# A change to a kernel

A Trainium2 kernel in raw Bass. Each change is traced through the code before it is run; then its result is given, and at the end why.

## The inputs

From the reference program:

~~~python
D_MODEL = 1024
BATCH = 1
SEQ = 512
DEPTH = 1
DEC_BATCH = 8
DEC_SEQ = 1
PAST_LEN = 2048
PAGE_SIZE = 128
NSA_HEADS = 8
NSA_KV_HEADS = 2
NSA_HD = 64
NSA_GROUP = NSA_HEADS // NSA_KV_HEADS
NSA_SCALE = NSA_HD ** -0.5
CMP_BLOCK = 32
CMP_STRIDE = 16
CMP_HID = 128
SEL_BLOCK = 64
SEL_TOP = 16
WINDOW = 512
SEL_Q_BLOCK = 64
WIN_Q_BLOCK = 128
FORCE_SCORE = 1e9
GDN_HEADS = 4
GDN_DK = 128
GDN_DV = 128
CONV_W = 4
GDN_CHUNK = 64
MEM_TOKENS = 256
MEM_HEADS = 4
MEM_HD = 128
MEM_SCALE = MEM_HD ** -0.5
D_FF = 4 * D_MODEL
ROPE_THETA = 10000.0
EPS = 1e-6
Q_NSA = NSA_HEADS * NSA_HD
KV_NSA = NSA_KV_HEADS * NSA_HD
GDN_QK = GDN_HEADS * GDN_DK
GDN_V = GDN_HEADS * GDN_DV
CONV_DIM = 2 * GDN_QK + GDN_V
MEM_Q = MEM_HEADS * MEM_HD
N_BRANCH = 3
IN_SPLITS = (Q_NSA, 6 * KV_NSA, 3 * NSA_HEADS, CONV_DIM, GDN_HEADS, GDN_HEADS, GDN_V, MEM_Q, N_BRANCH * D_MODEL)
IN_DIM = sum(IN_SPLITS)
kernel_name = 'hybrid_nsa_gdn_memory_decoder_step'
~~~

The reference program's inputs, by name, type and shape:

~~~text
x_prompt: float32 [1, 512, 1024]
x_sample: float32 [8, 1, 1024]
cache_cmp_kv: float32 [160, 128, 2, 2, 64]
cache_sel_kv: float32 [160, 128, 2, 2, 64]
cache_win_kv: float32 [8, 512, 2, 2, 64]
state_gdn: float32 [8, 4, 128, 128]
state_gdn_conv: float32 [8, 3, 1536]
cache_mem_kv: float32 [8, 256, 2, 4, 128]
page_table: int32 [8, 16]
mem_prompt: float32 [1, 256, 1024]
g_mix: float32 [1024]
w_in: float32 [1024, 6944]
nsa_q_norm: float32 [64]
nsa_k_norm: float32 [3, 64]
cmp_pe: float32 [2, 32, 64]
cmp_w1: float32 [2, 2048, 128]
cmp_w2: float32 [2, 128, 64]
gdn_conv_w: float32 [4, 1536]
gdn_A_log: float32 [4]
gdn_dt_bias: float32 [4]
gdn_o_norm: float32 [128]
g_mem: float32 [1024]
w_mem_kv: float32 [1024, 1024]
mem_q_norm: float32 [128]
mem_k_norm: float32 [128]
w_br_nsa: float32 [512, 1024]
w_br_gdn: float32 [512, 1024]
w_br_mem: float32 [512, 1024]
w_out: float32 [1024, 1024]
g_ffn: float32 [1024]
w_ff1: float32 [1024, 4096]
w_ff2: float32 [4096, 1024]
~~~

## The kernel

This version passes the check below. Parts that the changes do not touch are left out, as marked.

~~~python
from contextlib import ExitStack
import numpy as np
import concourse.bass as bass
from concourse import mybir
F32 = mybir.dt.float32
I32 = mybir.dt.int32
F32R = mybir.dt.float32r
ALU = mybir.AluOpType
ACT = mybir.ActivationFunctionType
AX = mybir.AxisListType.X
P = 128
DM = 1024
SEQ = 512
NB = 8
NT = SEQ + NB
TT = SEQ // P
HALF = NT // 2
WCOLS = 256
WM = WCOLS // P
KC = DM // P
# ... lines 21 to 23 left out
NH, NG, HD = 8, 2, 64
HPG = NH // NG
CB, CS = 32, 16
# ... lines 27 to 30 left out
GH, GD = 4, 128
MT, MH, MD = 256, 4, 128
CONV = 3 * GH * GD
CC = CONV // P
# ... lines 35 to 38 left out
C_Q, C_KV, C_GN, C_GDN, C_B, C_A, C_Z, C_QM, C_GB, C_END = (
# ... lines 40 to 45 left out
def rows(t):
    return P if t < TT else NB
def shape_constants():
    parts = {}
# ... lines 50 to 62 left out
    parts["cmpok"] = cm.reshape(P, -1) * 1.0
    parts["cmpbias"] = np.where(cm, 0.0, NEG).reshape(P, -1)
    half = HD // 2
    inv = np.float32(10000.0) ** (-np.arange(half, dtype=np.float32) / np.float32(half))
    posr = np.concatenate([pos, np.full((P, 1), PAST)], 1).astype(np.float32)
    ang = (posr[:, :, None] * inv[None, None, :]).astype(np.float32)
# ... lines 69 to 74 stand in the diff
    i, j = (r % PAGES * 8 + r // PAGES)[:, None], np.arange(NSEL)[None, :]
    parts["cmp2sel"] = ((i * CS < (j + 1) * 64) & (i * CS + CB > j * 64)) * 1.0
    parts["pagesel"] = (r[:, None] % PAGES == r[None, :] // (P // PAGES)) * 1.0
    parts["seqrow"] = (r[:, None] // PAGES == np.arange(NB)[None, :]) * 1.0
    parts["piece"] = (r % (P // PAGES))[:, None] * 1.0
    parts["seqmask"] = np.concatenate([np.arange(NB)[None, :] == 4 * a + r[:, None] // 32 for a in range(NB // 4)], 1) * 1.0
    at, off = {}, 0
    for k, v in parts.items():
        at[k] = (off, v.shape[1])
        off += v.shape[1]
    return np.concatenate([np.asarray(v, np.float32) for v in parts.values()], 1), at
# ... lines 86 to 96 left out
    def inc(self, ins, k=1):
# ... lines 98 to 100 left out
class Chain(Count):
    def __init__(self, sem, eng):
        super().__init__(sem)
        self.eng = eng
    def step(self, ins):
        self.inc(ins)
        self.eng.wait_ge(self.sem, self.n)
class Steps:
# ... lines 109 to 114 left out
    def wait(self, eng, name, t):
        if t >= 0:
            eng.wait_ge(self.sem, t * len(self.names) + self.names.index(name) + 1)
class Kernel:
    def __init__(self, nc, I, O, CONST):
        self.nc, self.I, self.O = nc, I, O
        self.stack = ExitStack()
        self.const_dram, self.const_at = CONST
    def sb_high(self, name, shape):
        n, at = -(-int(np.prod(shape[1:])) // 8) * 8, self.words // 8 * 8
# ... lines 125 to 131 left out
    def sb(self, name, shape):
        n, at = -(-int(np.prod(shape[1:])) // 8) * 8, 0
        for a, b in sorted(self.taken.values()):
            if at + n <= a:
                break
            at = max(at, b)
        assert at + n <= self.words and name not in self.taken, (name, at, n, self.taken)
        self.taken[name] = (at, at + n)
        return self.view(name, shape, F32)
    def view(self, name, shape, dtype):
        self.tensors += 1
        t = self.nc.alloc_sbuf_tensor_at(f"{name}_{self.tensors}", shape, dtype, offset=self.base + 4 * self.taken[name][0])
        return t[tuple(slice(0, n) for n in shape)]
# ... lines 145 to 148 left out
    def free(self, *names):
        for n in names:
            del self.taken[n]
    def sem(self, name):
        return self.stack.enter_context(self.nc.semaphore(name))
# ... lines 154 to 168 left out
    def C(self, name, a=None, b=None):
        off, n = self.const_at[name]
        a, b = a or 0, n if b is None else b
        return self.consts[:, off + a:off + b]
    def build(self):
        nc = self.nc
        with self.stack:
# ... lines 176 to 180 left out
            self.ps = self.stack.enter_context(nc.psum_tensor("ps", [P, 8, 512], F32))
# ... lines 182 to 184 left out
            self.w_high, self.w_split = self.sem("w_high"), self.sem("w_split")
            self.x_split = Count(self.sem("x_split"))
            self.issued, self.splits, self.loaded_at = 0, 0, []
            self.acc = self.sem("acc")
# ... lines 189 to 200 left out
        self.wh = [self.sbr(f"wh{i}", [P, KC, WCOLS]) for i in range(2)]
# ... lines 202 to 204 left out
    def load_tile(self, sp, srcs, chunks=KC):
        n, at = self.issued, 0
        if n >= 2:
            sp.wait_ge(self.w_split, n - 1)
# ... lines 209 to 218 left out
    def split_tile(self, dve, width=WCOLS, chunks=KC):
        n = self.splits
        dve.wait_ge(self.w_loaded[n % 2], self.loaded_at[n])
        if n >= 2:
            dve.wait_ge(self.acc, self.tile_end[n - 2])
        cut = lambda x: x[n % 2][:, 0:chunks, 0:width]
        self.high_low(dve, cut(self.wt), cut(self.wh), cut(self.wl), self.w_high, n + 1).then_inc(self.w_split, 1)
        self.splits += 1
    def tile_ready(self, pe):
        n = self.tiles
        pe.wait_ge(self.w_split, n + 1)
# ... lines 230 to 233 left out
        ins = self.high_low(dve, x, high, low, self.x_split.sem, self.x_split.n)
# ... lines 235 to 244 left out
    def stage_compress(self):
        nc, I, ps = self.nc, self.I, self.ps
# ... lines 247 to 258 left out
        raw = [self.view(n, [P, CS, 2, P], F32) for n in ("wt0", "raw1")]
        self.uT = self.sb("uT", [P, KC, NT])
# ... lines 261 to 264 left out
        self.uH, self.uL = self.sbr("uH", [P, KC, NT]), self.sbr("uT", [P, KC, NT])
# ... lines 266 to 276 left out
        n_square, n_mean, n_root, n_rstd, n_scaled, n_turned, n_kept = (
            self.local_sem("n_" + x) for x in ("square", "mean", "root", "rstd", "scaled", "turned", "kept"))
# ... lines 279 to 281 left out
        S = self.sem
        vec_loaded, const_loaded, w1_loaded, pt_loaded = S("vec_loaded"), S("const_loaded"), S("w1_loaded"), S("pt_loaded")
        chunk_in = [S("chunk_in0"), S("chunk_in1")]
        turned, kept = S("k_turned"), [S("k_kept0"), S("k_kept1")]
# ... lines 286 to 292 left out
        with nc.Block() as block:
# ... lines 294 to 325 left out
            def _(pe):
# ... lines 327 to 330 left out
                pe.transpose(ps[:, 7, 0:104], vrow[:, :], self.C("ident")[0:104, 0:104]).then_inc(gains_turned, 1)
                def turn(c, k):
# ... lines 333 to 336 left out
                    if u >= 4:
                        pe.wait_ge(kept[0], u - 3)
                        pe.wait_ge(kept[1], u - 3)
# ... lines 340 to 378 left out
                for c in range(NCH):
                    for k in range(2):
                        pe.wait_ge(kept[k], BANKS * min(c + 2, NCH))
# ... lines 382 to 403 left out
            def keep(eng, copy, c, k, g):
                v, j = k // (J // 2), k % (J // 2) * 2
                u = c * BANKS + k
                eng.wait_ge(turned, u + 1)
                if c >= 4:
                    eng.wait_ge(self.hid_ready, 2 * (c - 2))
                for e in range(2):
                    ins = copy(slot(c)[e * HD:(e + 1) * HD, v, j:j + 2, g], ps[g * HD:(g + 1) * HD, u % 4, :].rearrange("p (j e n) -> p e j n", j=2, e=2)[:, e])
                ins.then_inc(kept[g], 1)
# ... lines 413 to 449 left out
            def _(dve):
# ... lines 451 to 455 left out
                dve.tensor_scalar(ptS[:, :], self.C("seqrow"), ptF[:, :], None, ALU.mult).then_inc(counted, 1)
                dve.wait_ge(gains_turned, 1)
                dve.tensor_scalar(self.sel_rows[:, :], ps[:, 7, 104:104 + NB], float(P // PAGES), self.C("piece"), ALU.mult, ALU.add).then_inc(sel_numbered, 1)
# ... lines 459 to 513 left out
        self.wh = [self.sbr(f"wh{i}", [P, KC, WCOLS]) for i in range(2)]
    def norm_stage_setup(self, tag):
        n = dict(ss=self.sb("ss", [P, 8]), xn=[self.sb(f"xn{i}", [P, DM]) for i in range(2)],
                 junk=self.sb("nj", [P, DM]),
                 squares=self.sem("squares" + tag), mean=self.sem("mean" + tag), root=self.sem("root" + tag),
                 rstd=self.sem("rstd" + tag), scaled=self.sem("scaled" + tag), turned=self.sem("turned" + tag), kept=self.sem("kept" + tag))
        self.n = n
        return n
    def norm_act(self, act, srcs, waits):
        n = self.n
        for i, (src, R, _, _) in enumerate(srcs):
# ... lines 525 to 533 left out
    def norm_dve(self, dve, srcs, parts):
        n, ps = self.n, self.ps
        dve.memset(n["ss"][:, :], 1.0).then_inc(n["mean"], 1)
        dve.wait_ge(n["squares"], len(srcs))
# ... lines 538 to 541 left out
        for i in range(len(srcs) + 1):
# ... lines 543 to 547 left out
            if i:
                _, R, dst, g = srcs[i - 1]
                for h in range(2):
                    dve.wait_ge(n["turned"], 2 * (i - 1) + h + 1)
                    b = (2 * (i - 1) + h) % 4
                    dve.tensor_tensor(dst[:, 4 * h:4 * h + 4, :], ps[:, b, :].rearrange("p (c t) -> p c t", c=4)[:, :, 0:R],
                                      self.gcol[:, g + 4 * h:g + 4 * h + 4].unsqueeze(2).broadcast_to([P, 4, R]), ALU.mult).then_inc(n["kept"], 1)
                dve.wait_ge(n["kept"], 2 * i)
                self.split_acts(dve, dst, *parts[i - 1])
    def norm_pe(self, pe, srcs):
        n, ps = self.n, self.ps
        for i, (_, R, _, _) in enumerate(srcs):
            pe.wait_ge(n["scaled"], i + 1)
            for h in range(2):
                u = 2 * i + h
                if u >= 4:
                    pe.wait_ge(n["kept"], u - 3)
# ... lines 565 to 568 left out
    def load_in_place(self, sp, srcs, slot, after):
        n, at = self.issued, 0
        sp.wait_ge(self.w_split, n - 1)
        if after is not None:
            sp.wait_ge(self.acc, self.tile_end[after])
# ... lines 574 to 578 left out
    def stage_inputs(self):
        nc, I, O, ps, W = self.nc, self.I, self.O, self.ps, WCOLS
        w_in, ident = I["w_in"], self.C("ident")
        self.mem_kv = mem_kv = self.sb("mem_kv", [P, 2, 2 * MH * MD])
        self.proj = proj = self.sb("proj", [P, TT + 1, TOKCOLS])
# ... lines 584 to 588 left out
        tiles, units, last_of, end_of = [], [], {}, {}
        U, M = (self.uH, self.uL), (self.memH, self.memL)
        NK = 3 * NG
        for k in range(2 * MH * MD // W):
            tiles.append([I["w_mem_kv"][:, W * k:W * k + W]])
            for t in range(2):
                units.append((len(tiles) - 1, "mem", t, W, W * k))
        last_of["mem"] = len(units) - 1
        def token_tiles(name, parts):
# ... lines 598 to 606 stand in the diff
        for k in range(CONV // W):
            tiles.append([w_in[:, C_GDN + W * k:C_GDN + W * k + W]])
            for m in range(WM):
                for e in range(2):
                    units.append((len(tiles) - 1, "column", (WM * k + m, m), HALF, e * HALF))
            last_of["conv", k] = len(units) - 1
        token_tiles("z", [([w_in[:, a:a + W]], tok_col(a)) for a in range(C_Z, C_QM, W)])
        NT_, NU = len(tiles), len(units)
# ... lines 615 to 621 stand in the diff
            self.tile_end.append(u0 + 1 + ends[n])
        self.units += NU
        for n in range(2, NT_):
# ... lines 625 to 634 stand in the diff
        self.knT = self.sb_high("knT", [P, 2, NB])
        scratch = self.sb("scratch", [P, 2560])
        sq, rot = scratch[:, 0:1024].rearrange("p (s n) -> p s n", s=2), scratch[:, 1024:1536]
        qbd = scratch[0:NB, 1536:2560].rearrange("p (h d) -> p h d", d=P)
        buf, newc, taps = scratch[0:3 * NB, 0:CONV], scratch[0:3 + NB, 0:CONV], scratch[:, 1536:2560].rearrange("p (s t) -> p s t", s=2)
        NS = NH + NK + MH
        ss = self.sb("ssq", [P, TT + 3, NS])
        self.beta, self.g = self.sb("beta", [P, TT + 1, GH]), self.sb("g", [P, TT + 1, GH])
        bufT, tmp, cs = self.sb("bufT", [P, CC, 3 * NB]), self.sb("ctmp", [P, 2, CC, NB]), self.sb("csum", [P, CC, NB])
        tmp2, nega = self.sb("gtmp", [P, 3, (TT + 1) * GH]), self.sb("nega", [P, GH])
        self.u_dram = [nc.dram_tensor("scratch_u" + x, (P, KC, NT), F32, kind="Internal").ap() for x in ("high", "low")]
        S = self.local_sem
# ... lines 647 to 657 stand in the diff
        base = {"mem": end("mem") + 0.5, "q": end("q") + 0.5, "m": end("m") + 0.5, "k": end("k") + 0.5}
        width = {"mem": 2.2, "q": 5.2, "m": 2.4, "k": 4.2}
        key_square = lambda g, t: base[g] + 1.3 * t
        key_root = lambda g: base[g] + 1.3 * row_tiles[g] + 0.6
        key_tile = lambda g, t: key_root(g) + 3.0 + width[g] * t
        key_side = lambda g, t: key_tile(g, t + 1) + 0.8
        key_conv = [max(end(("conv", 2 * i + 1)) + 1.0, key_tile("k", TT + 1) + 3.0 + 17.0 * i) for i in range(3)]
        key_new = end(("conv", 5)) + 2.0
        def evicted(eng, u):
            for e, engine in enumerate((True, False)):
# ... lines 668 to 673 stand in the diff
                return mem_kv[:, t, 0:MH * MD].rearrange("p (h d) -> p h d", d=MD), R
            if g == "q":
                return proj[0:R, t, 0:NH * HD].rearrange("p (h d) -> p h d", d=HD), R
            if g == "m":
                return proj[0:R, t, tok_col(C_QM):tok_col(C_QM) + MH * MD].rearrange("p (h d) -> p h d", d=MD), R
# ... lines 679 to 681 left out
        def sums(g, t=None):
            cols = {"mem": slice(NH + NK, NS), "q": slice(0, NH), "m": slice(NH + NK, NS), "k": slice(NH, NH + NK)}[g]
            off = TT + 1 if g == "mem" else 0
            return ss[:, off:off + row_tiles[g], cols] if t is None else ss[0:P if g == "mem" else rows(t), off + t, cols]
# ... lines 686 to 690 left out
        with nc.Block() as block:
            def dense_dve(dve):
                def split(n):
                    k = self.splits
                    cols = sum(x.shape[1] for x in tiles[n])
                    dve.wait_ge(self.w_loaded[k % 2], self.loaded_at[k])
# ... lines 697 to 706 stand in the diff
                    for k, u in sorted(events, key=lambda x: x[0]):
                        yield k
                        if u == "split":
                            split(n + 1)
                            continue
                        dve.wait_ge(acc, u0 + u + 1)
                        dve.tensor_copy(out_of(u), acc_of(u)).then_inc(kept[1], 1)
            def acc_of(u):
                _, kind, x, n, _ = units[u]
                return ps[0:rows(x) if kind == "token" else P, u % 4, 0:n]
            def out_of(u):
# ... lines 718 to 723 stand in the diff
            def heads_dve(dve, ch):
                yield -2.0
                ch.step(dve.memset(ss[:, :, :], 1.0))
                ready["start"] = ch.n
# ... lines 728 to 734 left out
                for g in groups:
# ... lines 736 to 746 left out
                    dve.wait_ge(roots, groups.index(g) + 1)
# ... lines 748 to 780 left out
                    if g == "q":
                        dve.wait_ge(zeroed, 2)
                        for j in range(NG):
                            ch.step(dve.tensor_copy(qbd[:, HPG * j:HPG * j + HPG, j * HD:(j + 1) * HD],
                                                    proj[0:NB, TT, j * HPG * HD:(j + 1) * HPG * HD].rearrange("p (h d) -> p h d", d=HD)))
                        ready["block"] = ch.n
# ... lines 787 to 804 stand in the diff
                yield end("ba") + 10.0
                dve.wait_ge(gact, 2)
                dve.tensor_scalar(tmp2[:, 1, :], tmp2[:, 1, :], 1.0, None, ALU.add).then_inc(gates, 1)
                yield end("ba") + 16.0
# ... lines 809 to 812 left out
                for i in range(3):
                    for c in range(4 * i, 4 * i + 4, 2):
                        yield key_conv[i] + 1.0 + 3.5 * (c - 4 * i)
                        if c == 4 * i:
# ... lines 817 to 819 left out
                            if i == 0:
                                dve.wait_ge(chain, ready["pad"])
                                dve.wait_ge(side_turned, side_at["block", 0] + 1)
# ... lines 823 to 840 left out
                dve.wait_ge(side_kept, side_at["buf", 2] + 1)
# ... lines 842 to 848 left out
                dve.wait_ge(side_turned, side_at["new", 2] + 1)
                dve.tensor_tensor(graw[:, :, SEQ:NT], cs[:, :, :], tmp[:, 0], ALU.add).then_inc(convd, 1)
# ... lines 851 to 856 left out
            def _(sp):
# ... lines 858 to 872 left out
                for i, name in enumerate(("cmp", "sel", "win")):
                    c = C_KV + 256 * i
                    sp.dma_start(O["p_" + name][0].rearrange("(t p) v g d -> p t (v g d)", p=P), proj[:, 0:TT, c:c + 256]).then_inc(stored, 16)
                    sp.dma_start(O["s_" + name][:, WIN - 1 if name == "win" else 0].rearrange("b v g d -> b (v g d)"), proj[0:NB, TT, c:c + 256]).then_inc(stored, 16)
                sp.wait_ge(side_kept, side_at["new", 2] + 1)
                sp.dma_start(O["p_conv"][0], newc[0:3, :]).then_inc(stored, 16)
                sp.dma_start(O["s_conv"][:, 2], newc[3:3 + NB, :]).then_inc(stored, 16)
                sp.wait_ge(stored, 16 * 13)
            @block.gpsimd
# ... lines 882 to 889 stand in the diff
                        yield at[u]
                        if n != last:
                            k = self.tiles
                            pe.wait_ge(self.w_split, k + 1)
                            W2 = (self.wh[k % 2], slot_of(n)[1])
                            self.tiles += 1
# ... lines 896 to 901 stand in the diff
                            X = M if kind == "mem" else U
                            lhsT, rhs = lambda i, c: X[i][:, c, x * P:x * P + (P if kind == "mem" else rows(x))], lambda i, c: W2[i][:, c, 0:N]
                        self.product3(pe, acc_of(u), lhsT, rhs).then_inc(acc, 1)
                def start_side(x):
                    v = side_at[x]
                    if v >= 4:
# ... lines 908 to 913 stand in the diff
                            x, R = head_rows(g, t)
                            pe.wait_ge(chain, ready[g, t])
                            b = start_side((g, t))
                            blocks = [x[:, 1 + i, :] for i in range(2)] if g == "k" else [x.rearrange("p h d -> p (h d)")[:, c * P:(c + 1) * P] for c in range(4)]
                            for c, y in enumerate(blocks):
                                ins = pe.transpose(ps[:, b, c * P:c * P + R], y, ident[0:R, 0:R])
                            ins.then_inc(side_turned, 1)
# ... lines 921 to 927 left out
                    ins.then_inc(side_turned, 1)
                    for i in range(3):
# ... lines 930 to 934 left out
                        ins.then_inc(side_turned, 1)
                    for i in range(3):
# ... lines 937 to 941 left out
                        ins.then_inc(side_turned, 1)
                by_key(dense(), heads())
            @block.scalar
            def _(act):
                def dense():
                    for u in range(NU):
# ... lines 948 to 953 stand in the diff
                    act.wait_ge(chain, ready["start"])
                    for g in groups:
                        for t in range(row_tiles[g]):
                            yield key_square(g, t)
# ... lines 958 to 965 left out
                        yield key_root(g) + 0.5
                        act.wait_ge(chain, ready["mean", g])
                        act.activation(sums(g), sums(g), ACT.Sqrt).then_inc(roots, 1)
                def sides():
# ... lines 970 to 975 stand in the diff
                            R = P if g == "mem" else rows(t)
                            s, o = slice(t * P, t * P + R), take((g, t))
                            if g == "k":
                                for j in range(NG):
# ... lines 980 to 982 left out
                                ins.then_inc(side_kept, 1)
                                continue
                            dst = {"mem": self.kmT, "q": self.qT, "m": self.qmT}[g][:, :, s]
                            act.copy(dst, o[:, :].rearrange("p (c t) -> p c t", c=4)[:, :, 0:R]).then_inc(side_kept, 1)
# ... lines 987 to 990 left out
                    act.copy(self.knT[:, :, :], o[:, NH * NB:(NH + 2) * NB].rearrange("p (h b) -> p h b", h=2)).then_inc(side_kept, 1)
                    act.wait_ge(chain, ready["k", TT])
                    act.dma_start(buf[:, :], I["state_gdn_conv"].rearrange("b j c -> (b j) c")).then_inc(buf_in, 16)
                    for i in range(3):
                        yield key_conv[0] + 4.6 + i
                        act.copy(bufT[:, 4 * i:4 * i + 4, :], take(("buf", i)).rearrange("p (c t) -> p c t", c=4)[:, :, 0:3 * NB]).then_inc(side_kept, 1)
                    for i in range(3):
                        yield key_new + 0.6 + i
                        o = take(("new", i))
                        if i == 0:
# ... lines 1001 to 1010 stand in the diff
                    yield end("ba") + 11.0
                    act.wait_ge(gates, 3)
                    act.activation(tmp2[:, 1, :], tmp2[:, 1, :], ACT.Ln).then_inc(gact, 1)
# ... lines 1014 to 1018 left out
                    evicted(act, NU - 1)
                    z = lambda R, t: proj[0:R, t, tok_col(C_Z):tok_col(C_Z) + GH * GD]
                    act.activation(z(P, slice(0, TT)), z(P, slice(0, TT)), ACT.Silu)
                    act.activation(z(NB, TT), z(NB, TT), ACT.Silu)
                    act.wait_ge(convd, 4)
# ... lines 1024 to 1030 stand in the diff
        b = {n: self.sb(f"g_{n}", [P, GH, P]) for n in names}
        b.update(X=[b["qn"], b["kn"]], XT=[b["kb"], b["qe"]], Am=[b["kbT"], b["qnT"]], Y=b["knT"], nWT=b["AT"], vn=b["E"])
        b.update(sq=self.sb("g_sq", [P, 2 * GH, P]), state=self.sb("g_state", [P, GH, P]), sc=self.sb("g_sc", [P, 12, GH]), so=self.sb("g_so", [P, GH]))
        L = self.LEVELS
# ... lines 1035 to 1050 left out
        L, b, p, v, a, g2, key, ps, cT = self.LEVELS, self.d, self.d_pe, self.d_dve, self.d_act, self.d_pool, self.delta_key, self.ps, self.cT
# ... lines 1052 to 1074 left out
        for name, n, after in (("qn", 1, "qn"), ("qe", 2, "qe"), ("kn", 0, "vb"), ("kb", 3, "kd")):
# ... lines 1076 to 1158 left out
        sc, so, sq, state, beta, ident, ps = b["sc"], b["so"], b["sq"], b["state"], self.beta[:, t, :], self.C("ident"), self.ps
# ... lines 1160 to 1229 left out
    def delta_pool(self, pool, t):
        L, b, p, v, a, g2, key = self.LEVELS, self.d, self.d_pe, self.d_dve, self.d_act, self.d_pool, self.delta_key
        sq, proj = b["sq"], self.proj
# ... lines 1233 to 1253 left out
    def stage_prompt_mixers(self):
        assert SEQ // 64 <= 16 and SEQ <= WIN
        nc, I, O, ps, proj = self.nc, self.I, self.O, self.ps, self.proj
# ... lines 1257 to 1261 left out
        XT, HT = self.sb("XT", [P, 4, SEQ // 2]), self.sb("HT", [P, 2, 2, PCMP])
# ... lines 1263 to 1271 left out
        S = self.local_sem
        w_loaded = S("d_w")
        turned, kept, gelu, small_ready, small_kept = (S("d_" + x) for x in ("turned", "kept", "gelu", "small", "smallkept"))
# ... lines 1275 to 1281 left out
        pairs = []
# ... lines 1283 to 1288 left out
        NU = len(pairs)
# ... lines 1290 to 1303 left out
        with nc.Block() as block:
            def cmp_pe(pe):
# ... lines 1306 to 1313 left out
                pe.wait_ge(kept, 4)
# ... lines 1315 to 1400 left out
            def cmp_act(act):
                yield 0
                for t in range(TT + 1):
                    act.activation(self.gate[0:rows(t), t, :], proj[0:rows(t), t, C_GN:C_GN + 24], ACT.Sigmoid).then_inc(gates, 1)
# ... lines 1405 to 1411 left out
                for qt in range(TT):
# ... lines 1413 to 1416 left out
                    for i in range(2):
# ... lines 1418 to 1420 left out
                        act.copy(PTc[:, HPG * i:HPG * i + HPG, :], ps[0:32, 2 + i, :].rearrange("p (h t) -> p h t", h=HPG)).then_inc(c_tk, 1)
            def pair_act(act):
# ... lines 1423 to 1432 left out
                def keep(u, r):
# ... lines 1434 to 1438 left out
                    act.copy(PTb[u % 2][:, r * n:r * n + w], ps[:, 2, 0:w]).then_inc(pt_kept, 1)
# ... lines 1440 to 1452 left out
            def cmp_dve(dve, ch):
                yield 4
                for q in range(2):
                    dve.wait_ge(turned, q + 1)
                    for g in range(NG):
# ... lines 1458 to 1461 left out
                        ins.then_inc(kept, 1)
# ... lines 1463 to 1470 left out
                for qt in range(TT):
# ... lines 1472 to 1482 left out
                    dve.tensor_tensor(sc[:, :, :], sc[:, :, :], over(self.C("cmpok", 32 * qt, 32 * qt + 32)), ALU.mult).then_inc(c_p, 1)
# ... lines 1484 to 1486 left out
                    dve.tensor_tensor(proj[:, qt, 0:NH * HD].rearrange("p (h d) -> p h d", d=HD), ps[:, 0, :].rearrange("p (h d) -> p h d", d=HD), g0, ALU.mult).then_inc(c_done, 1)
# ... lines 1488 to 1553 left out
    def stage_sample_attention(self):
        nc, I, O, ps, proj = self.nc, self.I, self.O, self.ps, self.proj
# ... lines 1556 to 1601 left out
        S = self.local_sem
# ... lines 1603 to 1606 left out
        turned, kept, s_done, s_read, nmax, p_ready, o_ready, o_read = (S("e_turned"), [S("e_kept0"), S("e_kept1")], S("e_scores"), S("e_sread"),
# ... lines 1608 to 1631 left out
        def wait_piece(eng, k):
            mine = gathered if pieces[k][0] == "sel" else fetched
            nth = sum((pieces[m][0] == "sel") == (pieces[k][0] == "sel") for m in range(k % RING, k + 1, RING))
            eng.wait_ge(mine[k % RING], 16 * nth)
# ... lines 1636 to 1648 left out
        with nc.Block() as block:
            def cmp_pe(pe, r):
# ... lines 1651 to 1661 left out
                pe.matmul(bank(2)[:, 0:NSEL], PTc[r][0:NCMP, :], self.C("cmp2sel")[0:NCMP, :], start=True, stop=True).then_inc(c_imp[r], 1)
# ... lines 1663 to 1667 left out
                pe.matmul(bank(0)[:, 0:NSEL], self.C("group"), imp[r][:, 0, :], start=True, stop=True).then_inc(c_imp[r], 1)
            def bank(pe, u):
                if u >= 2:
                    pe.wait_ge(kept[u % 2], u // 2)
                return ps[:, 5 + u % 2]
            def all_kept(pe, u):
                pe.wait_ge(kept[0], (u + 1) // 2)
                pe.wait_ge(kept[1], u // 2)
# ... lines 1676 to 1760 left out
            def load_free(eng, k):
                if k >= RING:
                    n = job_of[k - RING]
                    if pieces[k - RING][0] == "memk":
                        eng.wait_ge(turned, key_units[n] + 4 * GROUPS["mem"])
                    else:
                        eng.wait_ge(v_done, n + 1)
# ... lines 1768 to 1774 left out
            def _(sp):
                for k, (what, r) in enumerate(pieces):
# ... lines 1777 to 1783 left out
                    sp.dma_start(slot(k).rearrange("p (a c) -> p a c", a=src.shape[1]), src).then_inc(fetched[k % RING], 16)
# ... lines 1785 to 1792 left out
                for h in range(MH):
                    c = tok_col(C_QM) + h * MD
                    sp.dma_start(proj[0:NB, TT, c:c + MD], scr["mem"][:, h, h * MD:(h + 1) * MD]).then_inc(self.mem_back, 16)
            def keys_keep(eng, copy, n, mine):
                br, r = jobs[n]
                u = key_units[n]
                for i in range(GROUPS[br]):
                    for j in range(4):
                        yield turn_key(n, i, j)
                        if own(u) == mine:
                            eng.wait_ge(turned, u + 1)
                            if half_free(n, i):
                                eng.wait_ge(s_done, half_free(n, i))
                            src = ps[:, 5 + u % 2, :]
                            if br == "mem":
                                copy(KM[:, j, :, i * P:(i + 1) * P], src.rearrange("p (h t) -> p h t", h=MH)).then_inc(kept[mine], 1)
                            else:
                                copy(KT[:, i % 2, j, :], src).then_inc(kept[mine], 1)
                        u += 1
            def probs_keep(eng, copy, n, mine):
# ... lines 1813 to 1815 left out
                for i in range(NPROB(br) + (br != "mem")):
                    yield prob_key(n, i)
                    if own(u) == mine:
                        eng.wait_ge(turned, u + 1)
                        if n:
                            eng.wait_ge(v_done, n)
                        if i < NPROB(br):
                            copy(PT[:, i, 0:w, :], ps[:, 5 + u % 2, 0:w * P].rearrange("p (t q) -> p t q", t=w)).then_inc(kept[mine], 1)
                        else:
                            copy(PTn[:, :], ps[0:NB, 5 + u % 2, 0:P]).then_inc(kept[mine], 1)
# ... lines 1826 to 1831 left out
            def cmp_act(act, r):
# ... lines 1833 to 1837 left out
                act.copy(PTc[r][0:NCMP, :], ps[0:NCMP, 4 * r + 1, 0:P]).then_inc(c_ptk[r], 1)
# ... lines 1839 to 1884 left out
            def soft_dve(dve, ch, n):
# ... lines 1886 to 1905 left out
                dve.tensor_reduce(st[:, 0:1], Ss[:, 0:L + (br != "mem")], AX, ALU.max, negate=True).then_inc(nmax, 1)
                yield key(n + 1, 5.9)
                dve.wait_ge(p_ready, prob0[n + 1])
                if br != "mem":
                    if n:
                        dve.wait_ge(turned, prob_units[n - 1] + NPROB(jobs[n - 1][0]) + (jobs[n - 1][0] != "mem"))
                    dve.tensor_scalar(newp[:, :], self.C("seqmask", NB * r, NB * r + NB), Ss[:, L:L + 1], None, ALU.mult).then_inc(masked, 1)
# ... lines 1913 to 1940 left out
    def stage_gdn_sample(self):
        nc, I, O, ps, proj = self.nc, self.I, self.O, self.ps, self.proj
        ident, cTs = self.C("ident"), self.cTs
        HB = GH * NB
# ... lines 1945 to 1948 left out
        pairs = self.sb("s_pairs", [P, HB, 2])
# ... lines 1950 to 1958 left out
        S = self.sem
# ... lines 1960 to 1964 left out
        with nc.Block() as block:
# ... lines 1966 to 1976 left out
            def _(pe):
# ... lines 1978 to 1983 left out
                v.wait(pe, "pairs", 0)
# ... lines 1985 to 2001 left out
            def _(act):
# ... lines 2003 to 2005 left out
                p.wait(act, "rows", 0)
# ... lines 2007 to 2012 left out
            def _(dve):
# ... lines 2014 to 2030 left out
                v.done(dve.tensor_copy(pairs[:, :, 1], qkn[:, 0:HB]), "pairs", 0)
# ... lines 2032 to 2043 left out
                a.wait(dve, "rows", 0)
# ... lines 2045 to 2063 left out
    def merge_tiles(self):
        I, tiles = self.I, []
        for br, w in enumerate((I["w_br_nsa"], I["w_br_gdn"], I["w_br_mem"])):
            for a in range(0, DM, WCOLS):
                tiles.append(([I["w_in"][:, C_GB + DM * br + a:C_GB + DM * br + a + WCOLS]], KC))
# ... lines 2069 to 2074 left out
    def stage_turn(self):
        nc, ps, proj = self.nc, self.ps, self.proj
# ... lines 2077 to 2080 left out
        cols = (0, tok_col(C_Z), tok_col(C_QM))
        self.sb_high("uL", [P, KC, NT])
        self.uH, self.uL = self.sbr("uH", [P, KC, NT]), self.sbr("uL", [P, KC, NT])
# ... lines 2084 to 2110 left out
    def stage_merge(self):
        nc, I, ps, oH, oL = self.nc, self.I, self.ps, self.oH, self.oL
# ... lines 2113 to 2117 left out
        S = self.sem
# ... lines 2119 to 2121 left out
        acc, u0 = self.acc, self.units
        tiles, U = self.merge_tiles(), self.tile_units()
        NU, PAIRS = len(U), len(tiles) // 2
# ... lines 2125 to 2129 left out
        with nc.Block() as block:
# ... lines 2131 to 2139 left out
            def _(pe):
                pe.wait_ge(self.u_back, 32)
                for q in range(PAIRS):
                    w = self.tile_ready(pe)
                    for i, (m, tok) in enumerate(U):
# ... lines 2145 to 2147 left out
                        self.product3(pe, ps[:, u % 4, 0:HALF], lambda i, c: w[i][:, c, m * P:(m + 1) * P], lambda i, c: X[i][:, c, tok]).then_inc(acc, 1)
                    w = self.tile_ready(pe)
                    for i, (m, tok) in enumerate(U):
# ... lines 2151 to 2153 left out
                        self.product3(pe, ps[:, 4 + u % 4, 0:HALF], lambda i, c: w[i][:, c, m * P:(m + 1) * P],
                                      lambda i, c: O3[i][:, q // BP, c, tok], 4).then_inc(acc, 1)
            @block.scalar
            def _(act):
                for q in range(PAIRS):
                    for i, (m, tok) in enumerate(U):
                        u = q * NU + i
                        act.wait_ge(acc, u0 + 2 * q * NU + i + 1)
                        if q:
                            act.wait_ge(taken, u - NU + 1)
                        act.activation(sig[:, m, tok], ps[:, u % 4, 0:HALF], ACT.Sigmoid).then_inc(gated, 1)
            @block.vector
            def _(dve):
                self.split_tile(dve, chunks=tiles[0][1])
                self.split_tile(dve, chunks=tiles[1][1])
                for q in range(PAIRS):
                    for i, (m, tok) in enumerate(U):
# ... lines 2171 to 2175 left out
                        dve.wait_ge(acc, u0 + (2 * q + 1) * NU + i + 1)
# ... lines 2177 to 2191 left out
    def stage_out_ffn(self):
        nc, I, O, ps, h = self.nc, self.I, self.O, self.ps, self.h
        S = self.local_sem
# ... lines 2195 to 2207 left out
        acc, u0 = self.acc, self.units
        order, UN, NO = (0, 1, 2, 4, 3), TT + 1, DM // WCOLS
        token = lambda t: slice(t * P, t * P + rows(t))
        out_unit = [(n, t) for n in range(2) for t in range(UN)] + [(n, t) for t in order for n in (2, 3)]
        index = {x: u for u, x in enumerate(out_unit)}
# ... lines 2213 to 2219 left out
        U = [(m, slice(HALF * e, HALF * e + HALF)) for e in range(2) for m in range(WM)]
        QUARTERS, HT = DFF // DM, DM // WCOLS
        NU, QT = len(U), 2 * HT
# ... lines 2223 to 2229 left out
        with nc.Block() as block:
            @block.sync
            def _(sp):
# ... lines 2233 to 2236 left out
                def load(q, j):
                    sp.wait_ge(self.w_split, q * QT + (first + j - 1))
# ... lines 2239 to 2244 left out
                for k in range(HT):
                    cols = slice(WCOLS * k, WCOLS * k + WCOLS)
                    sp.wait_ge(added, UN * (k + 1))
                    sp.dma_start(O["y_prompt"][0].rearrange("(t p) d -> p t d", p=P)[:, :, cols], h[:, 0:TT, cols]).then_inc(stored, 16)
# ... lines 2249 to 2352 left out
            def _(dve):
# ... lines 2354 to 2405 left out
                def y_add(k, t):
                    cols = slice(WCOLS * k, WCOLS * k + WCOLS)
# ... lines 2408 to 2453 left out
    arrays, ins = {}, {}
    table, at = shape_constants()
# ... lines 2456 to 2458 left out
        ins[name] = nc.dram_tensor("in_" + name, a.shape, mybir.dt.from_np(a.dtype), kind="ExternalInput").ap()
# ... lines 2460 to 2465 left out
~~~

## The check

Each version is built for the chip and then run in the instruction-level simulator with its race detector on. The run must end, and the outputs must be finite and agree with the reference within bounds. A version can fail by a data race, a semaphore race, a deadlock, NaN or inf, wrong values, a read of memory that it has not written, or a refusal by the build. The simulator fills memory that was never written with NaN and refuses most reads of bytes that still belong to an earlier tile.

## Change 1, to the kernel above

~~~diff
--- before.py
+++ after.py
@@ -69,6 +69,7 @@
     cos, sin = np.cos(ang), np.sin(ang)
     parts["cos"] = np.concatenate([cos, cos], 2).reshape(P, -1)
     parts["sin"] = np.concatenate([-sin, sin], 2).reshape(P, -1)
+    parts["stack"] = (r[:, None] % 32 == np.arange(32)[None, :]) * 1.0
     h = r % 32
     same = (r[:, None] // 32 == r[None, :] // 32) & (h[:, None] // HPG == h[None, :] // HPG) & (h[:, None] < NH) & (h[None, :] < NH)
     parts["group"] = same * 1.0
@@ -598,9 +599,13 @@
             for srcs, a in parts:
                 tiles.append(srcs)
                 for t in range(TT + 1):
-                    units.append((len(tiles) - 1, "token", t, sum(x.shape[1] for x in srcs), a))
+                    kind = "sample" if t == 0 and name != "z" else "token"
+                    t = t if name == "z" else (t - 1) % (TT + 1)
+                    units.append((len(tiles) - 1, kind, t, sum(x.shape[1] for x in srcs), a))
             last_of[name] = len(units) - 1
-        token_tiles("ba", [([w_in[:, C_GN:C_GDN], w_in[:, C_B:C_Z]], C_GN)])
+        tiles.append([w_in[:, C_GN:C_GDN], w_in[:, C_B:C_Z]])
+        units += [(len(tiles) - 1, "ba", e, 256 + NB * e, 256 * e) for e in range(2)]
+        last_of["ba"] = len(units) - 1
         token_tiles("q", [([w_in[:, a:a + W]], a) for a in range(C_Q, C_KV, W)])
         token_tiles("m", [([w_in[:, a:a + W]], tok_col(a)) for a in range(C_QM, C_GB, W)])
         token_tiles("k", [([w_in[:, a:a + W]], a) for a in range(C_KV, C_GN, W)])
@@ -615,7 +620,7 @@
         acc, u0, first = self.acc, self.units, self.issued - 2
         at = [0.0]
         for _, kind, _, n, _ in units:
-            at.append(at[-1] + (2.87 if n >= 128 else 1.5))
+            at.append(at[-1] + (1.75 if kind in ("sample", "ba") else 2.87))
         ends = [max(u for u, x in enumerate(units) if x[0] == n) for n in range(NT_)]
         starts = [0] + [e + 1 for e in ends[:-1]]
         for n in range(NT_):
@@ -625,10 +630,15 @@
             self.loaded_at.append(self.loaded_at[first + n - 2] + 16 * len(tiles[n]))
         end = lambda name: at[last_of[name] + 1]
         slot_of = lambda n: slots[(0, 1, 2, 3, 4)[n] if n < 5 else (n - 5) % 2]
-        by_act = [u % 2 == 0 or u > last_of["k"] for u in range(NU)]
+        by_act = [u % 2 == 0 or u > last_of["k"] or x[1] in ("sample", "ba") for u, x in enumerate(units)]
+        samples = [u for u, x in enumerate(units) if x[1] == "sample"]
         count = [sum(by_act[x] == by_act[u] for x in range(u + 1)) for u in range(NU)]
         mh = self.view("memhl", [P, 8 * NT], F32)
         self.qT, self.kT = (mh[:, 4 * NT * i:4 * NT * (i + 1)].rearrange("p (c t) -> p c t", t=NT) for i in range(2))
+        parts = mh[0:NB, 4 * NT:4 * NT + 4 * W].rearrange("p (g n) -> p g n", g=4)
+        baT = mh[:, 4 * NT + 4 * W:4 * NT + 4 * W + NT]
+        us = self.sb("us", [P, KC, NB])
+        whF, UF = [self.view(f"wh{i}", [P, KC, W], F32) for i in range(2)], [self.view(x, [P, KC, NT], F32) for x in ("uH", "uT")]
         self.qmT = self.sb("qmT", [P, MH, NT])
         self.kmT = self.sb("kmT", [P, MH, MT])
         self.qblk = self.sb_high("qblk", [P, NB, 32])
@@ -647,11 +657,12 @@
         kept = S("in_kept_act"), S("in_kept_dve")
         squared, summed, roots, chain, zeroed, stored = (S("c_" + x) for x in ("squared", "summed", "roots", "chain", "zeroed", "stored"))
         side_turned, side_kept = S("side_turned"), S("side_kept")
+        us_ready, s_pairs, s_whole = (S("in_s_" + x) for x in ("tokens", "pairs", "whole"))
         buf_in, convd, gates, gact, f_chain = (S("f_" + x) for x in ("buf", "conv", "gates", "gact", "chain"))
         groups = ("mem", "q", "m", "k")
         row_tiles = {"mem": 2, "q": TT + 1, "m": TT + 1, "k": TT + 1}
         step0 = {"mem": 0, "q": 2, "m": 3 + TT, "k": 4 + 2 * TT}
-        side = ([("mem", t) for t in range(2)] + [(g, t) for g in ("q", "m", "k") for t in range(TT + 1)] + [("block", 0)]
+        side = ([("ba", 0)] + [("mem", t) for t in range(2)] + [(g, t) for g in ("q", "m", "k") for t in range(TT + 1)] + [("block", 0)]
                 + [("buf", i) for i in range(3)] + [("new", i) for i in range(3)])
         side_at = {x: v for v, x in enumerate(side)}
         side_bank = lambda x: 4 + side_at[x] % 4
@@ -668,6 +679,8 @@
                 n = sum(by_act[x] == engine for x in range(u + 1))
                 if n:
                     eng.wait_ge(kept[e], n)
+            if u >= samples[0]:
+                eng.wait_ge(s_whole, sum(x <= u for x in samples))
         def head_rows(g, t):
             R = P if g == "mem" else rows(t)
             if g == "mem":
@@ -697,10 +710,16 @@
                     if k >= 2:
                         dve.wait_ge(acc, self.tile_end[k - 2])
                     raw, low = (x[:, :, 0:cols] for x in slot_of(n))
+                    self.splits += 1
+                    if units[starts[n]][1] == "ba":
+                        dve.tensor_copy(whF[k % 2][:, 0:4, 0:cols], raw[:, 0:4]).then_inc(self.w_high, 1)
+                        dve.wait_ge(self.w_high, k + 1)
+                        dve.tensor_copy(whF[k % 2][:, 4:KC, 0:cols], raw[:, 4:KC]).then_inc(self.w_split, 1)
+                        return
                     self.high_low(dve, raw, self.wh[k % 2][:, :, 0:cols], low, self.w_high, k + 1).then_inc(self.w_split, 1)
-                    self.splits += 1
                 yield -1.0
                 split(0)
+                dve.tensor_tensor(us[:, :, :], UF[0][:, :, SEQ:NT], UF[1][:, :, SEQ:NT], ALU.add).then_inc(us_ready, 1)
                 for n in range(NT_):
                     events = [(at[starts[n]] + (0.1 if n < 6 else 6.5), "split")] if n + 1 < NT_ else []
                     events += [(at[u + 1], u) for u in range(starts[n], ends[n] + 1) if not by_act[u]]
@@ -718,6 +737,8 @@
                 _, kind, x, n, a = units[u]
                 if kind == "mem":
                     return mem_kv[:, x, a:a + n]
+                if kind == "ba":
+                    return baT[:, a:a + n]
                 if kind == "token":
                     return proj[0:rows(x), x, a:a + n]
                 return graw[:, x[0], 3 + a:3 + a + n]
@@ -787,18 +808,20 @@
                         dve.wait_ge(acc, self.tile_end[first + 4])
                         ch.step(dve.memset(graw[:, :, 0:3], 0.0))
                         ready["pad"] = ch.n
+            def ba_done(eng):
+                eng.wait_ge(side_kept, side_at["ba", 0] + 1)
             def conv_dve(dve, ch):
                 gf = self.g.rearrange("p t h -> p (t h)")
                 ba = lambda c, t, R: proj[0:R, t, tok_col(c):tok_col(c) + GH]
-                yield end("ba") + 1.5
-                evicted(dve, last_of["ba"])
+                yield end("ba") + 3.2
+                ba_done(dve)
                 ch.step(dve.memset(self.beta[:, :, :], 0.0))
                 ch.step(dve.memset(self.g[:, :, :], 0.0))
                 ch.inc(dve.tensor_copy(self.g[:, 0:TT, :], proj[:, 0:TT, tok_col(C_A):tok_col(C_A) + GH]))
                 ch.inc(dve.tensor_copy(self.g[0:NB, TT, :], ba(C_A, TT, NB)))
                 ch.step(dve.tensor_copy(self.beta[:, 0:TT, :], proj[:, 0:TT, tok_col(C_B):tok_col(C_B) + GH]))
                 dve.tensor_copy(self.beta[0:NB, TT, :], ba(C_B, TT, NB)).then_inc(gates, 1)
-                yield end("ba") + 3.0
+                yield end("ba") + 4.5
                 ch.step(dve.tensor_tensor(self.g[:, :, :], self.g[:, :, :], self.V("gdn_dt_bias").unsqueeze(1).broadcast_to([P, TT + 1, GH]), ALU.add))
                 ch.step(dve.tensor_scalar(tmp2[:, 0, :], gf, 0.0, None, ALU.max))
                 dve.scalar_tensor_tensor(tmp2[:, 1, :], gf, -1.0, gf, ALU.mult, ALU.max).then_inc(gates, 1)
@@ -882,8 +905,20 @@
             def _(pool):
                 pool.memset(self.qblk[:, :, :], 0.0).then_inc(zeroed, 1)
                 pool.memset(qbd[:, :, :], 0.0).then_inc(zeroed, 1)
+                for k, u in enumerate(samples):
+                    _, _, _, n, a = units[u]
+                    pool.wait_ge(kept[0], count[u])
+                    pool.tensor_tensor(parts[:, 0:2, 0:n], parts[:, 0:2, 0:n], parts[:, 2:4, 0:n], ALU.add).then_inc(s_pairs, 1)
+                    pool.wait_ge(s_pairs, k + 1)
+                    pool.tensor_tensor(proj[0:NB, TT, a:a + n], parts[:, 0, 0:n], parts[:, 1, 0:n], ALU.add).then_inc(s_whole, 1)
             @block.tensor
             def _(pe):
+                def quarters(out, lhsT, rhs):
+                    for r in range(2):
+                        for i in range(2):
+                            for g in range(4):
+                                ins = pe.matmul(out(g), lhsT(i, 2 * g + r), rhs(i, 2 * g + r), start=(r == 0 and i == 0), stop=(r == 1 and i == 1))
+                    return ins
                 def dense():
                     last = -1
                     for u, (n, kind, x, N, a) in enumerate(units):
@@ -896,6 +931,15 @@
                             last = n
                         if u >= 4:
                             pe.wait_ge(kept[0 if by_act[u - 4] else 1], count[u - 4])
+                        if kind == "sample":
+                            if u == samples[0]:
+                                pe.wait_ge(us_ready, 1)
+                            w = whF[k % 2], slot_of(n)[0]
+                            quarters(lambda g: ps[32 * g:32 * g + NB, u % 4, 0:N], lambda i, c: us[:, c, :], lambda i, c: w[i][:, c, 0:N]).then_inc(acc, 1)
+                            continue
+                        if kind == "ba":
+                            quarters(lambda g: ps[32 * g:32 * g + 32, u % 4, 0:N], lambda i, c: whF[k % 2][:, c, 0:32], lambda i, c: UF[i][:, c, a:a + N]).then_inc(acc, 1)
+                            continue
                         if kind == "column":
                             lhsT, rhs = lambda i, c: W2[i][:, c, x[1] * P:(x[1] + 1) * P], lambda i, c: U[i][:, c, a:a + HALF]
                         else:
@@ -908,6 +952,12 @@
                         pe.wait_ge(side_kept, v - 3)
                     return side_bank(x)
                 def heads():
+                    yield end("ba") + 1.4
+                    evicted(pe, last_of["ba"])
+                    b = start_side(("ba", 0))
+                    for t in range(TT + 1):
+                        ins = pe.matmul(ps[0:rows(t), b, 32 * t:32 * t + 32], baT[:, t * P:t * P + rows(t)], self.C("stack"), start=True, stop=True)
+                    ins.then_inc(side_turned, 1)
                     for g in groups:
                         for t in range(row_tiles[g]):
                             yield key_side(g, t)
@@ -948,6 +998,14 @@
                         if by_act[u]:
                             yield at[u + 1]
                             act.wait_ge(acc, u0 + u + 1)
+                            if units[u][1] == "sample":
+                                n, k = units[u][3], samples.index(u)
+                                if k:
+                                    act.wait_ge(s_whole, k)
+                                for g in range(4):
+                                    ins = act.copy(parts[:, g, 0:n], ps[32 * g:32 * g + NB, u % 4, 0:n])
+                                ins.then_inc(kept[0], 1)
+                                continue
                             act.copy(out_of(u), acc_of(u)).then_inc(kept[0], 1)
                 def roots_of():
                     yield -1.0
@@ -970,6 +1028,10 @@
                     def take(x):
                         act.wait_ge(side_turned, side_at[x] + 1)
                         return ps[:, side_bank(x)]
+                    yield end("ba") + 2.6
+                    o = take(("ba", 0))[:, 0:32 * (TT + 1)].rearrange("p (t n) -> p t n", n=32)
+                    act.copy(proj[:, 0:TT, C_GN:C_GN + 32], o[:, 0:TT])
+                    act.copy(proj[0:NB, TT, C_GN:C_GN + 32], o[0:NB, TT]).then_inc(side_kept, 1)
                     for g in groups:
                         for t in range(row_tiles[g]):
                             yield key_side(g, t) + 0.6
@@ -1001,10 +1063,10 @@
                             act.wait_ge(side_turned, side_at["buf", 2] + 1)
                         act.copy(newc[:, 512 * i:512 * i + 512], o[0:3 + NB, :]).then_inc(side_kept, 1)
                 def conv():
-                    yield end("ba") + 2.5
+                    yield end("ba") + 4.2
                     act.wait_ge(gates, 1)
                     act.activation(self.beta[:, :, :], self.beta[:, :, :], ACT.Sigmoid).then_inc(gact, 1)
-                    yield end("ba") + 5.0
+                    yield end("ba") + 6.5
                     act.wait_ge(gates, 2)
                     act.activation(tmp2[:, 1, :], tmp2[:, 1, :], ACT.Exp, scale=-1.0).then_inc(gact, 1)
                     act.activation(nega[:, :], self.V("gdn_A_log"), ACT.Exp).then_inc(gact, 1)
@@ -1024,7 +1086,7 @@
                     act.activation(graw[:, :, SEQ:NT], graw[:, :, SEQ:NT], ACT.Silu).then_inc(gact, 1)
                     act.wait_ge(gact, 5)
                 by_key(dense(), roots_of(), sides(), conv())
-        self.free("scratch", "ssq", "bufT", "ctmp", "csum", "gtmp", "nega", "uH", "uT", "wt0", "wt1", "wh0", "wh1")
+        self.free("scratch", "us", "ssq", "bufT", "ctmp", "csum", "gtmp", "nega", "uH", "uT", "wt0", "wt1", "wh0", "wh1")
     def delta_setup(self):
         S = self.local_sem
         names = ("qn", "kn", "kb", "qe", "kbe", "kd", "vb", "qnT", "knT", "kbT", "qeT", "E", "AT", "attT")
~~~

### Trace

1. Hunks in order.
 - Constants: new "stack" [128,32].
 - Tile list: q, m, k get a "sample" unit first, then t = 0..3. "ba" becomes one tile with two units.
 - Costs: 1.75 for sample and ba.
 - Views: `by_act`, `samples`; `parts` and `baT` inside "memhl"; new `us`; F32 views `whF`, `UF`.
 - Semaphores us_ready, s_pairs, s_whole; ("ba", 0) leads the side list.
 - `evicted` adds s_whole. DVE split has a ba branch and makes `us`. `out_of` has ba.
 - conv_dve waits for `ba_done`, later keys. Pool reduces `parts`.
 - PE `quarters`, sample, ba, and the stack product in a side bank. ACT sample eviction, ba side copy, moved keys. "us" is freed.

2. Units. mem has 1024/256 = 4 tiles of 2 units, u = 0..7. ba is tile 4, u = 8 and 9. q has tiles 5 and 6: u = 10 is the sample with x = (0-1)%5 = 4 = TT, then 11..14 have t = 0..3, and u = 15 is the next sample. `kind` is computed before `t` is changed, so the sample test sees the old t. Samples number 2 + 2 + 3 = 7; z keeps "token". Each unit increments acc once, so `tile_end` from `ends` stays right.

3. ba arithmetic. Units are (e, 256+8e, 256e): columns 0..255 and 256..519, ending at NT = 520; 264 fp32 fit one bank. The tile has 24 + 8 = 32 columns, matching `lhsT` 0:32. The split copies raw weights whole to `whF`, and i runs over `UF` high and low, so the sum is W·(uh+ul). Chunks 2g+r over g = 0..3 and r = 0..1 cover 0..7 once. Outputs fill partitions 32g..32g+31, so the 128-partition eviction reads only written rows. "stack" has ones where p%32 = n, and baT as lhsT sums the four groups into [rows, 32]. The columns C_GN..C_GN+31 are those of the old unit.

4. PSUM flags. Does start for group g clear another group's sum in the same bank? On trn2 the Trainium skill's PSUM page makes the zero region bank × written quadrant. Each g owns one quadrant, and its flag is set only at r=0, i=0. A sample with M=8 touches one quadrant. No clear crosses. All operands start at row 0 with K=128, so no different row tiles meet in a bank; column tiles at 0/32/64/96 are allowed starts by the TensorE page. The operands are F32 on both sides.

5. Sample arithmetic. `us` = UF[0]+UF[1] over SEQ:NT, 8 columns per chunk. The weights are `whF` (high) and `slot_of(n)[0]`, the raw view. Does that hold the low part rather than the raw weight? The slot definition is left out. `load_in_place` waits `self.acc` at `tile_end[after]` before refilling a slot, which is needed only if PE reads it, and the final free lists wt and wh but no wl. The printed lines point to low written over raw, so high + low is the weight.

6. Weight buffers. The split of ba: k=4 waits acc tile_end[2], copies chunks 0..3 with w_high, waits w_high 5, copies 4..7 with w_split. Both counters advance once, as `high_low` with k+1 does. `self.splits += 1` moved, but k was captured. PE waits w_split 5 before ba. The next writer of wh0 is split 6, which waits tile_end[4], after both ba units. Sample reads of `whF` and the slot end before their own tile_end. "wh0/1", "uH" and "uT" are all still taken, since the stage end frees them.

7. memhl overlap. It is 4160 words. kT begins at 2080, parts 2080..3103 on partitions 0..7, baT 3104..3623. memH and memL take 2×2048 words there and are read by units 0..7. ACT writes baT after acc u0+9 and parts after u0+11; matmuls complete in program order by the TensorE page, so the mem reads are over. The later writer is the k-group copy into kT by ACT. It passes `take(("k", t))`, whose PE transposes wait `ready["k", t]`, made from evicted k data. The printed `evicted` for that u demands s_whole 7. The line calling it for group k is left out. PE's read of baT ended before side_turned 1, which ACT has waited for.

8. parts reuse. Sample 0: ACT makes four copies, kept[0] on the last; Pool waits count[10], adds 2:4 into 0:2, s_pairs 1, waits 1, writes `proj[0:NB, TT, a:a+n]`, s_whole 1. Sample 1 (u=15): ACT waits s_whole 1 before overwriting. Sample 6 waits 6. The four ACT copies run in a strict FIFO, and the single increment is on the last. Pool sees only SBUF, and its own read after write has a wait. ACT shifts from 32g to 0, both quadrant starts.

9. PSUM reuse. Unit 14 uses bank 2 as unit 10 did, and waits kept[0] at count[10], incremented after all four copies. For u=9, u-4=5 is odd and DVE's; kept[1] is named by the same `by_act`. ba at odd u=9 goes to ACT in by_act, and DVE's event list skips it.

10. Side bank. ("ba", 0) is v=0, bank 4, no wait. Five start=True products write columns 0..159; bits clear but data stays, and nothing accumulates. ACT reads 0:128 rows for t<4 and 0:8 for t=4, all written. mem now has v=1,2; all printed waits use `side_at`, and side_kept rises once for ba. v=4 waits side_kept 1, which ACT reaches in list order.

11. Cycle between engines? With end(ba)=B: PE emits unit 10 at B, the stack product at B+1.4, unit 11 at B+1.75. PE waits for eviction of 8 and 9, on ACT at keys up to B. ACT emits unit 10's eviction at B+1.75 and side at B+2.6. DVE blocks at B+3.2 for that; ACT's mem root at B+0.7 needs DVE's mean, near B+0.2. mem's first side is end(mem)+9.7 = B+6.2, after ba, so generator order agrees. DVE's split 5 (before B) and split 6 (B+0.1) precede its block; split 6 waits on acc only for tile_end[4]. ACT at 4.2 and 6.5 follows DVE's 3.2 and 4.5; DVE's 10.0 needs gact 2 from 6.5. No cycle.

12. Shrunk keys. A q or m tile now costs 1.75+4×2.87 = 13.23 instead of 14.35. key_tile(q,4) is end(q)+31.4; m's root key is end(q)+26.5+7.6 = 34.1, and key_side(q,4) 37.4 precedes key_side(m,0) 40.3. Order holds, and PE's four-bank distance gives slack against crossed waits.

13. Initial bytes and space. `us` is written by DVE after split 0 from uH and uT filled in an earlier stage; PE waits us_ready before sample 0, and later samples follow. "stack" comes with the table whose width is derived. Growth is 256 bytes for `us` plus 128 for the constant; the total cannot be formed.

14. Weighing. No fault was found. The riskiest new accesses are the parts/baT overlays, closed by acc before, `act.wait_ge(s_whole, k)` between and `evicted` after, and the low half read through `slot_of(n)[0]`, which rests on a left-out definition. The forecast is a pass, with residue in builder limits on column-tiled fp32 and in unseen lines.

Verdict before the run: it passes the check (chance of passing: 79 in 100).

### Result

The version read memory that it had not written, or went out of bounds.

~~~text
RuntimeError: Attempt to read data for sbuf tensor uH_57_1671 (id: 62) accessed memory that's potentially conflicting with
  - uH_25_73 (line 144, 
~~~

## Trying a fix

The message refuses a read through uH_57_1671 because its bytes may conflict with uH_25_73; the rest of the text is cut. `view` allocates a new tensor at each call, and its allocation is line 144 of the changed file. uH_57 is therefore likely `UF[0]`, a later allocation over "uH"; the earlier one is likely `self.uH`, through which the bytes were written. The line that creates `whF, UF` set the fault off. The token sum for `us` reads both `UF` views after split 0, before ba's matmuls read them. Samples repeat the slip: `high_low` fills `self.wh` and `low`, while PE reads `whF` and `slot_of(n)[0]`. A repair must read each operand through the tensor that wrote it, yet as F32. A bitcast of the written operand does this without a copy. ba's weights may keep `whF`, which writes and reads them.

~~~diff
--- before.py
+++ after.py
@@ -639,5 +639,5 @@
         baT = mh[:, 4 * NT + 4 * W:4 * NT + 4 * W + NT]
         us = self.sb("us", [P, KC, NB])
-        whF, UF = [self.view(f"wh{i}", [P, KC, W], F32) for i in range(2)], [self.view(x, [P, KC, NT], F32) for x in ("uH", "uT")]
+        whF = [self.view(f"wh{i}", [P, KC, W], F32) for i in range(2)]
         self.qmT = self.sb("qmT", [P, MH, NT])
         self.kmT = self.sb("kmT", [P, MH, MT])
@@ -720,5 +720,5 @@
                 yield -1.0
                 split(0)
-                dve.tensor_tensor(us[:, :, :], UF[0][:, :, SEQ:NT], UF[1][:, :, SEQ:NT], ALU.add).then_inc(us_ready, 1)
+                dve.tensor_tensor(us[:, :, :], U[0][:, :, SEQ:NT].bitcast(F32), U[1][:, :, SEQ:NT].bitcast(F32), ALU.add).then_inc(us_ready, 1)
                 for n in range(NT_):
                     events = [(at[starts[n]] + (0.1 if n < 6 else 6.5), "split")] if n + 1 < NT_ else []
@@ -935,9 +935,8 @@
                             if u == samples[0]:
                                 pe.wait_ge(us_ready, 1)
-                            w = whF[k % 2], slot_of(n)[0]
-                            quarters(lambda g: ps[32 * g:32 * g + NB, u % 4, 0:N], lambda i, c: us[:, c, :], lambda i, c: w[i][:, c, 0:N]).then_inc(acc, 1)
+                            quarters(lambda g: ps[32 * g:32 * g + NB, u % 4, 0:N], lambda i, c: us[:, c, :], lambda i, c: W2[i][:, c, 0:N].bitcast(F32)).then_inc(acc, 1)
                             continue
                         if kind == "ba":
-                            quarters(lambda g: ps[32 * g:32 * g + 32, u % 4, 0:N], lambda i, c: whF[k % 2][:, c, 0:32], lambda i, c: UF[i][:, c, a:a + N]).then_inc(acc, 1)
+                            quarters(lambda g: ps[32 * g:32 * g + 32, u % 4, 0:N], lambda i, c: whF[k % 2][:, c, 0:32], lambda i, c: U[i][:, c, a:a + N].bitcast(F32)).then_inc(acc, 1)
                             continue
                         if kind == "column":
~~~

The token sum, ba's moving operand and both sample weight parts now name the tensors that own their bytes, and the dtype given to the engines stays F32. Semaphore counts and the space total do not change. The new risk is that `bitcast` appears nowhere in the printed lines, so its acceptance for F32R operands is assumed. The first refusal may also have hidden a fault in the column-tiled products or the overlays. A pass is the likelier outcome. Chance of passing: 72 in 100.

The patched version passed the check.

The pass confirms that `bitcast` on these operands is accepted and that the renamed reads satisfy the check; the patched version was not run on a chip. For the reported read the patch only quiets the check: both names give the same address and four-byte width, and no wait changes. It gives up nothing of the change. The sample-weight hunk was not tested alone, and where `low` lies rests on the left-out slot definition. The printed code shows no other place to mend.

## Why change 1 failed

The deciding rule comes from the check's statement on bytes of an earlier tile: for most reads, bytes have to be read through the tensor that wrote them, even where a second name gives the same address. Before the change, the products read `U` and `W2 = (self.wh[k % 2], slot_of(n)[1])`, the handles that had been written.

For the activations only the checker objects. The `slot_of(n)[0]` read would be harmless only if both entries share bytes, which the printed lines do not settle.

The trace in hindsight. Step 13 went wrong. It said `us` is written "from uH and uT filled in an earlier stage" and looked only at who filled the bytes, not under which handle. Step 6 likewise took "uH" and "uT" being taken as enough, but `self.taken` governs addresses, not handles. The printed `self.tensors += 1` and the earlier `self.uH, self.uL = self.sbr("uH", ...), self.sbr("uT", ...)` pointed to this before the run, though `sbr` itself is left out.

Step 5 asked whether `slot_of(n)[0]` holds the low part but never asked about its name, and it let `whF` pass for sample tiles, where the split writes `self.wh`. Step 14's "No fault was found" falls with these. The patched version keeps `whF` for the ba tile, whose split writes through it. The unit counts and the keys of steps 2, 11 and 12 recount correctly.

To carry over. When a change adds a view over an existing buffer, for another dtype or for any other reason, check that the last write of those bytes went through that same handle. If it went through another, read the handle that was written, with a `bitcast` where the dtype differs, or write through the new view too, as the ba tile does with `whF`. Each `view` call here allocates a new tensor.
